# A change to a kernel

A Trainium2 kernel in Tile. Each change is traced through the code before it is run; then its result is given, and at the end why.

## The inputs

From the reference program:

~~~python
D_MODEL = 2048
BATCH = 1
SEQ = 512
DEPTH = 1
PLE_DIM = 256
A_HEADS = 16
A_KV_GROUPS = 4
A_REP = A_HEADS // A_KV_GROUPS
HEAD_DIM = 64
A_WIDTH = A_HEADS * HEAD_DIM
A_KV_WIDTH = A_KV_GROUPS * HEAD_DIM
CMP_LEN = 32
CMP_STRIDE = 16
CMP_RATIO = CMP_LEN // CMP_STRIDE
SEL_BLOCK = 64
SEL_TOP_N = 16
WINDOW = 512
Q_BLOCK = 128
FORCE_BONUS = 1000.0
B_WIDTH = D_MODEL // 2
B_GROUPS = 8
B_GROUP_DIM = B_WIDTH // B_GROUPS
B_CHUNK = 128
N_BRANCHES = 2
NEG = -1e30
EPS = 1e-6
IN_SPLITS = [A_WIDTH,
             6 * A_KV_WIDTH,
             3 * A_HEADS,
             A_WIDTH,
             2 * B_WIDTH,
             B_WIDTH,
             N_BRANCHES * D_MODEL]
IN_WIDTH = int(sum(IN_SPLITS))
SPLIT_IDX = [int(c) for c in np.cumsum(IN_SPLITS)[:-1]]
kernel_name = "hybrid_nsa_gmlp_gated_block"
_drawn_inputs = setup_inputs
def setup_inputs(seed: int = 0) -> dict:
    key = jax.random.key(seed)
    ks = jax.random.split(key, 24)
    f32 = jnp.float32
    nrm = lambda k, shape, sc: jax.random.normal(k, shape, f32) * sc
    L = DEPTH
    return {
        "x": nrm(ks[0], (BATCH, SEQ, D_MODEL), 1.0),
        "p": nrm(ks[1], (DEPTH, BATCH, SEQ, PLE_DIM), 1.0),
        "norm_g": 1.0 + nrm(ks[2], (L, D_MODEL), 0.05),
        "w_in": nrm(ks[3], (L, D_MODEL, IN_WIDTH), D_MODEL ** -0.5),
        "cmp_pe_k": nrm(ks[4], (L, CMP_LEN, HEAD_DIM), 0.1),
        "cmp_w1_k": nrm(ks[5], (L, CMP_LEN, HEAD_DIM, HEAD_DIM), (CMP_LEN * HEAD_DIM) ** -0.5),
        "cmp_w2_k": nrm(ks[6], (L, HEAD_DIM, HEAD_DIM), HEAD_DIM ** -0.5),
        "cmp_pe_v": nrm(ks[7], (L, CMP_LEN, HEAD_DIM), 0.1),
        "cmp_w1_v": nrm(ks[8], (L, CMP_LEN, HEAD_DIM, HEAD_DIM), (CMP_LEN * HEAD_DIM) ** -0.5),
        "cmp_w2_v": nrm(ks[9], (L, HEAD_DIM, HEAD_DIM), HEAD_DIM ** -0.5),
        "ln_v_g": 1.0 + nrm(ks[10], (L, B_WIDTH), 0.05),
        "ln_v_b": nrm(ks[11], (L, B_WIDTH), 0.02),
        "sgu_w": nrm(ks[12], (L, B_GROUPS, B_CHUNK, B_CHUNK), B_CHUNK ** -0.5),
        "sgu_b": 1.0 + nrm(ks[13], (L, B_GROUPS, B_CHUNK), 0.05),
        "w_up_a": nrm(ks[14], (L, A_WIDTH, D_MODEL), A_WIDTH ** -0.5),
        "w_up_b": nrm(ks[15], (L, B_WIDTH, D_MODEL), B_WIDTH ** -0.5),
        "w_out": nrm(ks[16], (L, D_MODEL, D_MODEL), D_MODEL ** -0.5),
        "w_ple": nrm(ks[17], (L, PLE_DIM, D_MODEL), PLE_DIM ** -0.5),
        "w_ple_gate": nrm(ks[18], (L, D_MODEL, D_MODEL), D_MODEL ** -0.5),
        "final_g": 1.0 + nrm(ks[19], (D_MODEL,), 0.05),
    }
def setup_inputs(seed=0):
    import zlib
    import numpy as np
    out = dict(_drawn_inputs(seed))
    spreads = {}
    factors = {'norm_g': 2.693,
     'cmp_pe_k': 8.0,
     'cmp_w1_k': 4.451,
     'cmp_w2_k': 4.421,
     'cmp_pe_v': 21.044,
     'ln_v_g': 8.0,
     'ln_v_b': 33.621,
     'sgu_b': 6.026}
    for name, (base, spread) in spreads.items():
        noise = np.random.default_rng([zlib.crc32(name.encode()), seed]).standard_normal(out[name].shape)
        drawn = base * np.exp(spread * noise) if base else spread * noise
        out[name] = __import__('jax').numpy.asarray(drawn.astype(out[name].dtype))
    for name, factor in factors.items():
        out[name] = (out[name] * factor).astype(out[name].dtype)
    return out
~~~

## The kernel

This version passes the check below.

~~~python
import math
from collections import deque
from contextlib import ExitStack
import numpy as np
import concourse.bass as bass
import concourse.tile as tile
from concourse import mybir
from concourse._compat import with_exitstack
from concourse.masks import make_identity
F32 = mybir.dt.float32
F32R = mybir.dt.float32r
BF16 = mybir.dt.bfloat16
AF = mybir.ActivationFunctionType
ALU = mybir.AluOpType
AX = mybir.AxisListType
PSUM = bass.MemoryType.PSUM
P = 128
S = 512
D = 2048
TT = S // P
KT = D // P
HEADS = 16
GROUPS = 4
HD = 64
NCMP = 32
EPS = 1e-6
MASKED = -3.0e32
C_Q, C_KV, C_G, C_ZA, C_UV, C_ZB, C_M = 0, 1024, 2560, 2608, 3632, 5680, 6704
SLOPE = [float(v) for v in np.power(
    np.float32(2.0), -8.0 * np.arange(1, HEADS + 1, dtype=np.float32) / HEADS).astype(np.float32)]
class Job:
    def __init__(self, name, kind, w, c0, cols, kt, act, evac, banks=None, tail=0):
        self.name, self.kind, self.w, self.c0, self.cols, self.kt = name, kind, w, c0, cols, kt
        self.act, self.evac, self.banks, self.tail = act, evac, banks, tail
        self.per_sub = max(1, 512 // cols)
        self.per_load = 2 * self.per_sub
@with_exitstack
def kernel_body(ctx: ExitStack, tc: tile.TileContext, x, p, norm_g, w_in,
                      pe_k, w1_k, w2_k, pe_v, w1_v, w2_v, ln_g, ln_b, sgu_w, sgu_b,
                      w_up_a, w_up_b, w_out, w_ple, w_ple_gate, final_g, out):
    nc = tc.nc
    x, out = x[0], out[0]
    p = p[0, 0]
    norm_g, w_in, ln_g, ln_b, sgu_w, sgu_b = norm_g[0], w_in[0], ln_g[0], ln_b[0], sgu_w[0], sgu_b[0]
    pe_k, w1_k, w2_k, pe_v, w1_v, w2_v = pe_k[0], w1_k[0], w2_k[0], pe_v[0], w1_v[0], w2_v[0]
    w_up_a, w_up_b, w_out, w_ple, w_ple_gate = w_up_a[0], w_up_b[0], w_out[0], w_ple[0], w_ple_gate[0]
    ctx.enter_context(tc.manual_schedule())
    const = ctx.enter_context(tc.tile_pool(name="const", bufs=1))
    stream = ctx.enter_context(tc.tile_pool(name="stream", bufs=3))
    acts = ctx.enter_context(tc.tile_pool(name="acts", bufs=1))
    psum = ctx.enter_context(tc.tile_pool(name="psum", bufs=2, space=PSUM))
    def bank(kind, name):
        return psum.tile([P, 512], F32, tag=kind, name=name)
    ident = const.tile([P, P], F32, name="ident")
    make_identity(nc, ident)
    eps_t = const.tile([P, 1], F32, name="eps_t")
    nc.gpsimd.memset(eps_t, EPS)
    warm = const.tile([P, 1], F32, name="warm")
    nc.scalar.activation(warm, eps_t, AF.Sqrt)
    ph_act = ExitStack()
    actp = ph_act.enter_context(tc.tile_pool(name="actp", bufs=1, side="right"))
    act_h = actp.tile([P, KT, S], F32R, name="act_h")
    act_l = actp.tile([P, KT, S], F32R, name="act_l")
    ob_h = acts.tile([P, 8, S], F32R, name="ob_h")
    ob_l = acts.tile([P, 8, S], F32R, name="ob_l")
    deferred = []
    def flush():
        todo = list(deferred)
        deferred.clear()
        for f in todo:
            f()
    def high(hi, src, scale=None):
        if scale is None:
            nc.scalar.copy(hi, src)
        else:
            nc.scalar.mul(hi, src, scale)
    def low(hi, lo, src, scale=None):
        if scale is None:
            nc.vector.tensor_tensor(out=lo, in0=src, in1=hi.bitcast(F32), op=ALU.subtract)
        else:
            nc.vector.scalar_tensor_tensor(out=lo, in0=src, scalar=scale, in1=hi.bitcast(F32),
                                           op0=ALU.mult, op1=ALU.subtract)
    def split(hi, lo, src, scale=None, later=False):
        high(hi, src, scale)
        if later:
            deferred.append(lambda: low(hi, lo, src, scale))
        else:
            low(hi, lo, src, scale)
    jobs, subs, loads = [], [], []
    background = deque()
    def add_job(job):
        first = 0
        while first < job.kt:
            n = min(job.per_load, job.kt - first)
            loads.append((job, first, n))
            for k in range(first, first + n, job.per_sub):
                subs.append((job, k, min(job.per_sub, first + n - k), len(loads) - 1))
            first += n
        jobs.append(job)
    raw, parts = {}, {}
    state = {"loads": 0, "high": 0, "low": 0}
    def load_to(i):
        while state["loads"] <= min(i, len(loads) - 1):
            job, k0, n = loads[state["loads"]]
            t = stream.tile([P, n, job.cols], F32, tag="raw", name="raw")
            nc.sync.dma_start(t, job.w[k0 * P:(k0 + n) * P, job.c0:job.c0 + job.cols]
                              .rearrange("(k p) c -> p k c", p=P))
            raw[state["loads"]] = (t, k0)
            state["loads"] += 1
    def split_to(i):
        while state["high"] <= min(i + 1, len(subs) - 1):
            job, k, n, li = subs[state["high"]]
            load_to(li + 1)
            t, k0 = raw[li]
            if k >= job.kt - job.tail:
                hi = f_tiles["th"][:, k - job.kt + job.tail:][:, :n]
            else:
                hi = stream.tile([P, n, job.cols], F32R, tag="hi", name="hi", bufs=4)
            src = t[:, k - k0:k - k0 + n]
            high(hi, src)
            parts[state["high"]] = [hi, None, src]
            state["high"] += 1
        while state["low"] <= min(i, len(subs) - 1):
            job, k, n, li = subs[state["low"]]
            pt = parts[state["low"]]
            if k >= job.kt - job.tail:
                pt[1] = f_tiles["tl"][:, k - job.kt + job.tail:][:, :n]
            else:
                pt[1] = stream.tile([P, n, job.cols], F32R, tag="lo", name="lo")
            low(*pt)
            state["low"] += 1
    done = set()
    def gemm():
        si = 0
        for job in jobs:
            if job.kind == "T":
                ps = bank("g", "ps_" + job.name)
            else:
                ps = [bank(b, f"ps_{job.name}{t}") for t, b in enumerate(job.banks)]
            k = 0
            while k < job.kt - job.tail:
                flush()
                split_to(si + 2 + (k if job.tail else 0))
                for _ in range(2):
                    if background:
                        background.popleft()()
                n = subs[si][2]
                hi, lo, _ = parts.pop(si)
                for j in range(n):
                    ah, al = job.act(k)
                    st, sp = k == 0, k == job.kt - 1
                    if job.kind == "T":
                        nc.tensor.matmul(ps, hi[:, j], ah, start=st, stop=False)
                        nc.tensor.matmul(ps, hi[:, j], al, start=False, stop=False)
                        nc.tensor.matmul(ps, lo[:, j], ah, start=False, stop=sp)
                        yield
                    else:
                        for t in range(TT):
                            o, sl = ps[t][:, :job.cols], slice(t * P, t * P + P)
                            nc.tensor.matmul(o, ah[:, sl], hi[:, j], start=st, stop=False)
                            nc.tensor.matmul(o, ah[:, sl], lo[:, j], start=False, stop=False)
                            nc.tensor.matmul(o, al[:, sl], hi[:, j], start=False, stop=sp)
                            if t < TT - 1:
                                yield
                        if not sp:
                            yield
                    k += 1
                si += 1
            if job.tail:
                split_to(si + job.tail - 1)
                wt = [parts.pop(si + i) for i in range(job.tail)]
                si += job.tail
                for t in range(TT):
                    sl = slice(t * P, t * P + P)
                    for i, (hi, lo, _) in enumerate(wt):
                        ah, al = job.act(k + i)
                        nc.tensor.matmul(ps[t], ah[:, sl], hi[:, 0], start=False, stop=False)
                        nc.tensor.matmul(ps[t], ah[:, sl], lo[:, 0], start=False, stop=False)
                        nc.tensor.matmul(ps[t], al[:, sl], hi[:, 0], start=False, stop=i == job.tail - 1)
                        yield
                    job.evac(ps, t)
            else:
                job.evac(ps)
            done.add(job.name)
            yield
    run = None
    def fill(n):
        for _ in range(n):
            if next(run, None) is None and False:
                return
    def finish(name):
        while name not in done:
            next(run)
        flush()
    ph_ab = ExitStack()
    mid = ph_ab.enter_context(tc.tile_pool(name="mid", bufs=1))
    ph_o = ExitStack()
    o32 = None
    def h_act(k):
        return act_h[:, k], act_l[:, k]
    vt = mid.tile([P, 2, TT, GROUPS, 2 * HD], F32R, name="vt")
    gates = mid.tile([P, TT, 48], F32, name="gates")
    kc_h = mid.tile([P, GROUPS, NCMP], F32R, name="kc_h")
    kc_l = mid.tile([P, GROUPS, NCMP], F32R, name="kc_l")
    vc = mid.tile([P, GROUPS, HD], F32, name="vc")
    def kk(b, g):
        return g * 2 + b
    def evac_k(b, a):
        def f(ps):
            g0, g1 = kk(b, 2 * a), kk(b, 2 * a + 1)
            lo_r, up_r = slice(0, 64), slice(64, 128)
            for dst, srow, g in ((lo_r, lo_r, g0), (up_r, up_r, g1), (up_r, lo_r, g0), (lo_r, up_r, g1)):
                nc.scalar.copy(ob_h[dst, g], ps[srow])
            for dst, srow, g in ((lo_r, lo_r, g0), (up_r, up_r, g1), (up_r, lo_r, g0), (lo_r, up_r, g1)):
                nc.vector.tensor_tensor(out=ob_l[dst, g], in0=ps[srow], in1=ob_h[srow, g].bitcast(F32),
                                        op=ALU.subtract)
        return f
    def evac_v(b):
        def f(ps):
            for t in range(TT):
                src = ps[t][:, :256].rearrange("p (g d) -> p g d", g=GROUPS)
                split(vt[:, b, t, :, 0:HD], vt[:, b, t, :, HD:], src)
                if b == 1:
                    nc.scalar.activation(gates[:, t], ps[t][:, 256:304], AF.Tanh, scale=0.5)
                    nc.vector.tensor_scalar(out=gates[:, t], in0=gates[:, t], scalar1=1.0, scalar2=0.5,
                                            op0=ALU.add, op1=ALU.mult)
        return f
    qs = {}
    def evac_q(ft):
        def f(ps):
            for hh in range(2):
                h = 2 * ft + hh
                sc = 0.125 / SLOPE[h]
                q = mid.tile([P, S], F32R, tag="qs", name=f"qs{h}", bufs=6)
                a = slice(64 * hh, 64 * hh + 64)
                b = slice(64 - 64 * hh, 128 - 64 * hh)
                split(q[a], q[b], ps[a], sc, later=True)
                qs[h] = q
        return f
    half_done = set()
    tmp_pool = {}
    def put_o(ft, sl, t):
        if (ft, sl.start) in half_done:
            nc.gpsimd.tensor_tensor(out=o32[:, ft, sl], in0=o32[:, ft, sl], in1=t, op=ALU.mult)
        else:
            nc.gpsimd.tensor_copy(o32[:, ft, sl], t)
            half_done.add((ft, sl.start))
    def evac_za(ft):
        def f(ps):
            t = tmp_pool["p"].tile([P, S], F32, tag="zt", name="zt", bufs=tmp_pool["n"])
            nc.scalar.activation(t, ps, AF.Tanh, scale=0.5)
            def gate():
                nc.vector.scalar_tensor_tensor(out=t, in0=t, scalar=1.0, in1=ps, op0=ALU.add, op1=ALU.mult)
                for sl in (slice(256, 512), slice(0, 256)):
                    put_o(ft, sl, t[:, sl])
            deferred.append(gate)
        return f
    xs, ys = ("g", "g", "s", "s"), ("t", "t", "o", "o")
    vs_b, vw_b = ("t", "t", "s", "s"), ("o", "o", "t", "t")
    tok = {}
    def evac_c(which, a):
        def f(ps):
            t = tok[which]
            g0, g1 = 2 * a, 2 * a + 1
            nc.scalar.copy(t[0:64, g0, 1:513], ps[0:64])
            nc.vector.tensor_copy(t[64:128, g1, 0:512], ps[64:128])
            nc.scalar.copy(t[64:128, g0, 0:512], ps[0:64])
            nc.vector.tensor_copy(t[0:64, g1, 1:513], ps[64:128])
        return f
    for a in range(2):
        add_job(Job(f"kc{a}", "T", w_in, C_KV + 128 * a, 128, KT, h_act, evac_c("k", a)))
    for a in range(2):
        add_job(Job(f"vc{a}", "T", w_in, C_KV + 256 + 128 * a, 128, KT, h_act, evac_c("v", a)))
    for b, c in ((0, 512), (1, 1024)):
        for a in range(2):
            add_job(Job(f"k{b}{a}", "T", w_in, C_KV + c + 128 * a, 128, KT, h_act, evac_k(b, a)))
    add_job(Job("vs", "N", w_in, C_KV + 768, 256, KT, h_act, evac_v(0), vs_b))
    add_job(Job("vw", "N", w_in, C_KV + 1280, 304, KT, h_act, evac_v(1), vw_b))
    def q_job(ft):
        add_job(Job(f"q{ft}", "T", w_in, C_Q + 128 * ft, 128, KT, h_act, evac_q(ft)))
    def z_job(ft):
        add_job(Job(f"za{ft}", "T", w_in, C_ZA + 128 * ft, 128, KT, h_act, evac_za(ft)))
    for s in "q0 q1 z0 q2 q3 z1 z2 q4 q5 z3 q6 q7 z4 z5 z6 z7".split():
        (q_job if s[0] == "q" else z_job)(int(s[1]))
    phase_b_units = 16 * 14
    c_tiles = {}
    def evac_vn(c):
        def f(ps):
            vn, st = c_tiles["vn"], c_tiles["st"]
            for t in range(TT):
                nc.scalar.activation(vn[:, t, 512 * c:512 * c + 512], ps[t], AF.Gelu_apprx_tanh)
                nc.vector.bn_stats(st[:, t, c], vn[:, t, 512 * c:512 * c + 512])
        return f
    def evac_u(ft):
        def f(ps):
            nc.scalar.activation(c_tiles["uz"][:, ft], ps, AF.Gelu_apprx_tanh)
        return f
    def evac_zb(ft):
        def f(ps):
            uz = c_tiles["uz"]
            t = tmp_pool["p"].tile([P, S], F32, tag="zt", name="zt", bufs=tmp_pool["n"])
            nc.scalar.activation(t, ps, AF.Tanh, scale=0.5)
            nc.vector.scalar_tensor_tensor(out=t, in0=t, scalar=1.0, in1=ps, op0=ALU.add, op1=ALU.mult)
            nc.vector.tensor_tensor(out=t, in0=t, in1=uz[:, ft], op=ALU.mult)
            split(ob_h[:, ft], ob_l[:, ft], t, 0.5)
        return f
    for c in range(2):
        add_job(Job(f"vn{c}", "N", w_in, C_UV + 1024 + 512 * c, 512, KT, h_act, evac_vn(c), (vs_b, vw_b)[c]))
    for ft in range(8):
        add_job(Job(f"u{ft}", "T", w_in, C_UV + 128 * ft, 128, KT, h_act, evac_u(ft)))
    for ft in range(8):
        add_job(Job(f"zb{ft}", "T", w_in, C_ZB + 128 * ft, 128, KT, h_act, evac_zb(ft)))
    oa = {}
    def oa_act(k):
        return oa["h"][:, k], oa["l"][:, k]
    def ob_act(k):
        return ob_h[:, k], ob_l[:, k]
    merge_tiles = {}
    def evac_gate(f, n):
        def e(ps):
            t = tmp_pool["p"].tile([P, S], F32, tag=f"sig{n}", name=f"sig{n}")
            nc.scalar.activation(t, ps, AF.Tanh, scale=0.5)
            merge_tiles[n] = t
            if f == KT - 1 and n == 1:
                for i in range(KT - 1):
                    background.append(merged_split(i))
        return e
    split_done = set()
    def merged_split(f):
        def e():
            split(act_h[:, f], act_l[:, f], merge_tiles["m"][:, f], 0.5)
            split_done.add(f)
            if len(split_done) == KT:
                for tt in range(TT):
                    nc.gpsimd.dma_start(x2[:, tt], x[tt * P:tt * P + P])
        return e
    def evac_up(f, n):
        def e(ps):
            t = merge_tiles[n]
            nc.vector.scalar_tensor_tensor(out=t, in0=t, scalar=1.0, in1=ps, op0=ALU.add, op1=ALU.mult)
            if n == 1:
                nc.gpsimd.tensor_tensor(out=merge_tiles["m"][:, f], in0=merge_tiles[0], in1=t, op=ALU.add)
                if f == KT - 1:
                    background.append(merged_split(f))
        return e
    for f in range(KT):
        add_job(Job(f"ma{f}", "T", w_in, C_M + 128 * f, 128, KT, h_act, evac_gate(f, 0)))
        add_job(Job(f"mb{f}", "T", w_in, C_M + D + 128 * f, 128, KT, h_act, evac_gate(f, 1)))
        add_job(Job(f"ua{f}", "T", w_up_a, 128 * f, 128, 8, oa_act, evac_up(f, 0)))
        add_job(Job(f"ub{f}", "T", w_up_b, 128 * f, 128, 8, ob_act, evac_up(f, 1)))
    def merged_act(k):
        while k not in split_done:
            background.popleft()()
        return act_h[:, k], act_l[:, k]
    def evac_out(cg):
        def e(ps):
            while len(split_done) < KT:
                background.popleft()()
            for t in range(TT):
                sl = x2[:, t, 512 * cg:512 * cg + 512]
                nc.vector.tensor_tensor(out=sl, in0=sl, in1=ps[t], op=ALU.add)
        return e
    add_job(Job("pl0", "N", w_ple, 0, 512, 2, lambda k: p_act(k), lambda ps: evac_ple(0)(ps), ys))
    for cg in range(4):
        add_job(Job(f"wo{cg}", "N", w_out, 512 * cg, 512, KT, merged_act, evac_out(cg), (xs, ys)[cg % 2]))
    def x2_act(k):
        return (oa["h"], oa["l"])[0][:, k] if k < 8 else ob_h[:, k - 8], \
            oa["l"][:, k] if k < 8 else ob_l[:, k - 8]
    f_tiles = {}
    def p_act(k):
        return f_tiles["ph"][:, k], f_tiles["pl"][:, k]
    def evac_ple(cg):
        def e(ps):
            t = f_tiles["pool"].tile([P, TT, 512], F32, tag="ple", name="ple")
            for i in range(TT):
                nc.scalar.copy(t[:, i], ps[i])
            f_tiles["ple"] = t
        return e
    def ple_add(cg, t, sg):
        nc.vector.scalar_tensor_tensor(out=sg, in0=sg, scalar=1.0, in1=f_tiles["ple"][:, t],
                                       op0=ALU.add, op1=ALU.mult)
        sl = x2[:, t, 512 * cg:512 * cg + 512]
        nc.vector.scalar_tensor_tensor(out=sl, in0=sg, scalar=0.5, in1=sl, op0=ALU.mult, op1=ALU.add)
        return sl
    def evac_ple_gate(cg):
        def e(ps):
            sg = [f_tiles["pool"].tile([P, 512], F32, tag="sg", name="sg", bufs=4) for _ in range(TT)]
            for t in range(TT):
                nc.scalar.activation(sg[t], ps[t], AF.Tanh, scale=0.5)
            for t in range(TT):
                sl = ple_add(cg, t, sg[t])
                def squares(t=t, sl=sl):
                    nc.scalar.activation(sg[t], sl, AF.Square, accum_out=f_tiles["ss"][:, t, cg:cg + 1])
                    nc.gpsimd.tensor_tensor(out=sl, in0=sl, in1=f_tiles["fg"][:, 512 * cg:512 * cg + 512], op=ALU.mult)
                background.append(squares)
        return e
    def evac_last(ps, t):
        ss, fg = f_tiles["ss"], f_tiles["fg"]
        sg = f_tiles["pool"].tile([P, 512], F32, tag="sg", name="sg", bufs=4)
        nc.scalar.activation(sg, ps[t], AF.Tanh, scale=0.5)
        if t == TT - 1:
            nc.scalar.activation(warm, eps_t, AF.Sqrt)
        sl = ple_add(3, t, sg)
        nc.scalar.activation(sg, sl, AF.Square, accum_out=ss[:, t, 3:4])
        if t == 0:
            return
        first = 0 if t == 1 else t
        r = f_tiles["pool"].tile([P, 2, 2], F32, tag="rs", name="rs")
        w = t + 1 - first
        nc.vector.tensor_reduce(out=r[:, 0, :w], in_=ss[:, first:t + 1], axis=AX.X, op=ALU.add)
        nc.scalar.activation(r[:, 1, :w], r[:, 0, :w], AF.Sqrt, bias=eps_t, scale=1.0 / D)
        nc.vector.reciprocal(r[:, 0, :w], r[:, 1, :w])
        for i in range(first, t + 1):
            rs = r[:, 0, i - first:i - first + 1]
            nc.vector.tensor_scalar(out=x2[:, i, :1536], in0=x2[:, i, :1536], scalar1=rs, scalar2=None, op0=ALU.mult)
            nc.vector.scalar_tensor_tensor(out=x2[:, i, 1536:], in0=x2[:, i, 1536:], scalar=rs, in1=fg[:, 1536:],
                                           op0=ALU.mult, op1=ALU.mult)
            nc.sync.dma_start(out[i * P:i * P + P], x2[:, i])
        if t == TT - 2:
            nc.scalar.activation(warm, eps_t, AF.Tanh)
    for cg in range(4):
        if cg:
            add_job(Job(f"pl{cg}", "N", w_ple, 512 * cg, 512, 2, p_act, evac_ple(cg), ys))
        add_job(Job(f"pg{cg}", "N", w_ple_gate, 512 * cg, 512, KT, x2_act,
                    evac_ple_gate(cg) if cg < 3 else evac_last, xs, tail=0 if cg < 3 else 8))
    run = gemm()
    with tc.tile_pool(name="xin", bufs=4, side="right") as xin:
        xt = [xin.tile([P, D], F32, tag="xt", name=f"xt{t}") for t in range(TT)]
        gb = xin.tile([P, D], F32, name="gb", bufs=1)
        nc.sync.dma_start(xt[0], x[0:P])
        nc.sync.dma_start(gb, bass.AP(tensor=norm_g.tensor, offset=norm_g.offset, ap=[[0, P], [1, D]]))
        for t in range(1, TT):
            nc.sync.dma_start(xt[t], x[t * P:t * P + P])
        load_to(1)
        def normalise(t):
            sq = xin.tile([P, D], BF16, tag="sq", name="sq", bufs=1)
            st = xin.tile([P, 2], F32, tag="st", name="st")
            nc.scalar.activation(sq, xt[t], AF.Square, accum_out=st[:, 0:1])
            nc.scalar.activation(st[:, 1:2], st[:, 0:1], AF.Sqrt, bias=eps_t, scale=1.0 / D)
            nc.vector.reciprocal(st[:, 0:1], st[:, 1:2])
            nc.vector.scalar_tensor_tensor(out=xt[t], in0=xt[t], scalar=st[:, 0:1], in1=gb,
                                           op0=ALU.mult, op1=ALU.mult)
        normalise(0)
        for t in range(TT):
            if t + 1 < TT:
                normalise(t + 1)
            else:
                split_to(1)
            for kg in range(4):
                b = bank("st"[kg % 2], "ps_x")
                for j in range(4):
                    k = 4 * kg + j
                    nc.tensor.transpose(b[:, j * P:j * P + P], xt[t][:, k * P:k * P + P], ident)
                bv = b.rearrange("p (k t) -> p k t", k=4)
                split(act_h[:, 4 * kg:4 * kg + 4, t * P:t * P + P], act_l[:, 4 * kg:4 * kg + 4, t * P:t * P + P], bv)
    orow = ph_o.enter_context(tc.tile_pool(name="orow", bufs=1, side="right"))
    o32 = orow.tile([P, 8, S], F32, name="o32")
    b0 = mid.tile([P, S], F32, name="b0")
    c0 = mid.tile([P, TT, NCMP], F32, name="c0")
    cm = mid.tile([P, NCMP], F32, name="cm")
    nc.gpsimd.iota(b0, pattern=[[1, S]], base=-384, channel_multiplier=-1, allow_small_or_imprecise_dtypes=True)
    nc.gpsimd.affine_select(out=b0, in_=b0, pattern=[[-1, S]], compare_op=ALU.is_ge, fill=MASKED,
                            base=384, channel_multiplier=1)
    nc.gpsimd.iota(c0, pattern=[[-P, TT], [16, NCMP]], base=31, channel_multiplier=-1,
                   allow_small_or_imprecise_dtypes=True)
    nc.gpsimd.affine_select(out=c0, in_=c0, pattern=[[P, TT], [-16, NCMP]], compare_op=ALU.is_ge, fill=MASKED,
                            base=-31, channel_multiplier=1)
    nc.gpsimd.memset(cm, 1.0)
    nc.gpsimd.affine_select(out=cm, in_=cm, pattern=[[-16, NCMP]], compare_op=ALU.is_ge, fill=0.0,
                            base=-31, channel_multiplier=1)
    with tc.tile_pool(name="cmp", bufs=1) as cmp:
        w1t, w2t, pet = {}, {}, {}
        for n, w1, w2, pe in (("k", w1_k, w2_k, pe_k), ("v", w1_v, w2_v, pe_v)):
            w1t[n] = cmp.tile([P, 16, HD], F32, name="w1" + n)
            nc.gpsimd.dma_start(w1t[n], w1.rearrange("l d e -> (l d) e").rearrange("(m p) e -> p m e", p=P))
            w2t[n] = cmp.tile([HD, 2, HD], F32, name="w2" + n)
            pet[n] = cmp.tile([NCMP, 2, HD], F32, name="pe" + n)
            for i in range(2):
                nc.gpsimd.dma_start(w2t[n][:, i], w2)
                nc.gpsimd.dma_start(pet[n][:, i], pe)
            tok[n] = cmp.tile([P, GROUPS, 546], F32, name="tok" + n)
            nc.gpsimd.memset(tok[n][:, :, 512:546], 0.0)
            nc.gpsimd.memset(tok[n][:, :, 0:1], 0.0)
        finish("kc1")
        for n in "kv":
            b = bank("t", "ps_pe")
            nc.tensor.transpose(b[:, :NCMP], pet[n].rearrange("l i d -> l (i d)"), ident[:NCMP, :NCMP])
            nc.vector.tensor_copy(tok[n][0:64, 0, 513:545], b[0:64, :NCMP])
            nc.vector.tensor_copy(tok[n][64:128, 0, 512:544], b[64:128, :NCMP])
        finish("vc1")
        hid = {}
        def hidden(n):
            b = bank("o", "ps_hid")
            o = b[:HD, :132].rearrange("p (g n) -> p g n", g=GROUPS)
            for m in range(16):
                nc.tensor.matmul(o, w1t[n][:, m], tok[n][:, :, 1 + 2 * m:2 + 2 * m + 512:16],
                                 start=m == 0, stop=m == 15)
                if m % 4 == 3:
                    fill(1)
            c = cmp.tile([HD, 1], F32, name="c" + n)
            nc.vector.tensor_copy(c, b[:HD, 32:33])
            y = cmp.tile([HD, GROUPS, NCMP], F32, name="y" + n)
            nc.vector.tensor_scalar(out=y, in0=o[:, :, :NCMP], scalar1=c, scalar2=None, op0=ALU.add)
            t = cmp.tile([HD, GROUPS, NCMP], F32, name="t" + n)
            nc.scalar.activation(t, y, AF.Tanh, scale=0.5)
            nc.vector.scalar_tensor_tensor(out=y, in0=t, scalar=1.0, in1=y, op0=ALU.add, op1=ALU.mult)
            if n == "k":
                h = cmp.tile([HD, GROUPS, NCMP], F32, name="hidk")
                nc.vector.tensor_scalar(out=h, in0=y, scalar1=0.5, scalar2=None, op0=ALU.mult)
            else:
                h = cmp.tile([HD, GROUPS, 4, NCMP], F32, name="hidv")
                for r in range(4):
                    nc.vector.tensor_scalar(out=h[:, :, r], in0=y, scalar1=0.5, scalar2=None, op0=ALU.mult)
            hid[n] = h
        fill(4)
        hidden("k")
        fill(6)
        hidden("v")
        fill(6)
        b = bank("o", "ps_kc")
        nc.tensor.matmul(b[:, :128], w2t["k"].rearrange("e i f -> e (i f)"),
                         hid["k"].rearrange("e g n -> e (g n)"), start=True, stop=True)
        split(kc_h, kc_l, b[:, :128].rearrange("p (g n) -> p g n", g=GROUPS))
        b = bank("o", "ps_vc")
        for g in range(GROUPS):
            nc.tensor.matmul(b[:, g * HD:g * HD + HD], hid["v"][:, g].rearrange("e r n -> e (r n)"),
                             w2t["v"][:, 0], start=True, stop=True)
        nc.vector.tensor_copy(vc, b[:, :256].rearrange("p (g d) -> p g d", g=GROUPS))
        finish("q1")
    ph_b = ph_ab.enter_context(ExitStack())
    att = ph_b.enter_context(tc.tile_pool(name="att", bufs=1))
    tmp_pool.update(p=att, n=1)
    kcp = att.tile([P, 2, 224], F32R, name="kcp")
    vcb = att.tile([P, 2, P], F32, name="vcb")
    nc.vector.memset(kcp.bitcast(F32), 0.0)
    nc.gpsimd.memset(vcb, 0.0)
    slots = []
    for ft in range(8):
        slots += [(ft, 3, (0,)), (ft, 3, (1,)), (ft, 2, (0,)), (ft, 2, (1,)), (ft, 1, (0, 1)), (ft, 0, (0, 1))]
    prob, obank, oc_t, pct_t = {}, {}, {}, {}
    MOVE = {}
    def scores(s):
        ft, i, br = slots[s]
        finish(f"q{ft}")
        g, n = ft // 2, (i + 1) * P
        st = att.tile([P, 2, 2, 2], F32, tag="st", name="st", bufs=6)
        pts = []
        for hh in range(2):
            h = 2 * ft + hh
            b = bank("s", "ps_s")
            q = qs[h][:, i * P:i * P + P]
            o = b[:, :len(br) * n].rearrange("p (b n) -> p b n", b=len(br))
            s0 = kk(br[0], g)
            nc.tensor.matmul(o, q, ob_h[:, s0:s0 + len(br), :n], start=True, stop=False)
            nc.tensor.matmul(o, q, ob_l[:, s0:s0 + len(br), :n], start=False, stop=True)
            pt = att.tile([P, S], F32, tag="prob", name="prob", bufs=6)
            for j in range(len(br)):
                nc.vector.tensor_tensor_reduce(
                    out=pt[:, j * n:j * n + n], in0=o[:, j], in1=b0[:, 512 - n:], scale=-SLOPE[h], scalar=3.0e38,
                    op0=ALU.add, op1=ALU.min, accum_out=st[:, 0, j, hh:hh + 1])
            pts.append(pt)
        def exps():
            for hh in range(2):
                for j in range(len(br)):
                    sl = pts[hh][:, j * n:j * n + n]
                    nc.scalar.activation(sl, sl, AF.Exp, bias=st[:, 0, j, hh:hh + 1], scale=-1.0,
                                         accum_out=st[:, 1, j, hh:hh + 1])
        deferred.append(lambda: deferred.append(exps))
        prob[s] = (pts, st)
    def weigh(s):
        ft, i, br = slots[s]
        n, nb = (i + 1) * P, len(br)
        pts, st = prob[s]
        nc.vector.reciprocal(st[:, 1, :nb], st[:, 1, :nb])
        gv = gates[:, i].rearrange("p (b h) -> p b h", b=3)[:, 1 + br[0]:1 + br[0] + nb, 2 * ft:2 * ft + 2]
        nc.vector.tensor_tensor(out=st[:, 0, :nb], in0=st[:, 1, :nb], in1=gv, op=ALU.mult)
        for hh in range(2):
            for j in range(nb):
                sl = pts[hh][:, j * n:j * n + n]
                nc.vector.tensor_scalar(out=sl, in0=sl, scalar1=st[:, 0, j, hh:hh + 1], scalar2=None, op0=ALU.mult)
    def blocks(s):
        ft, i, br = slots[s]
        if i == 0:
            return [[(0, 0), (1, 0)]]
        res = []
        for j in range(len(br)):
            ks = list(range(i + 1))
            for a in range(0, len(ks), 2):
                res.append([(j, k) for k in ks[a:a + 2]])
        return res
    moved = {}
    def transpose_probs(s, bi):
        ft, i, br = slots[s]
        n = (i + 1) * P
        pts, _ = prob[s]
        bl = blocks(s)[bi]
        b = bank("t", "ps_t")
        for e, (j, k) in enumerate(bl):
            for hh in range(2):
                c = j * n + k * P
                nc.tensor.transpose(b[:, (2 * e + hh) * P:(2 * e + hh + 1) * P], pts[hh][:, c:c + P], ident)
        w = 256 * len(bl)
        hi = att.tile([P, S], F32R, tag="pth", name="pth", bufs=3)
        lo = att.tile([P, S], F32R, tag="ptl", name="ptl", bufs=3)
        split(hi[:, :w], lo[:, :w], b[:, :w], later=True)
        moved[s, bi] = (hi, lo)
    def values(s, bi):
        ft, i, br = slots[s]
        g = ft // 2
        bl = blocks(s)
        hi, lo = moved.pop((s, bi))
        if i % 2 == 1 and br[0] == 0 and bi == 0:
            obank[ft, i // 2] = bank("o", "ps_o")
        o = obank[ft, i // 2][:, (i % 2) * 256:(i % 2) * 256 + 256]
        for e, (j, k) in enumerate(bl[bi]):
            w = vt[:, br[j], k, g]
            first = br[j] == 0 and bi == 0 and e == 0
            last = br[j] == 1 and bi == len(bl) - 1 and e == len(bl[bi]) - 1
            nc.tensor.matmul(o, w, hi[:, e * 256:e * 256 + 256], start=first, stop=False)
            nc.tensor.matmul(o, w, lo[:, e * 256:e * 256 + 256], start=False, stop=last)
        if i % 2 == 0 and br[-1] == 1 and bi == len(bl) - 1:
            fold(ft, i // 2)
    def fold(ft, hf):
        o = obank.pop((ft, hf)).rearrange("p (i h q) -> p i h q", i=2, h=2)
        t = att.tile([P, S], F32, tag="zt", name="fold")[:, :256].rearrange("p (i q) -> p i q", i=2)
        sl = slice(256 * hf, 256 * hf + 256)
        nc.scalar.copy(t[0:64], o[64:128, :, 0])
        nc.scalar.copy(t[64:128], o[0:64, :, 1])
        def add():
            nc.vector.tensor_tensor(out=t[0:64], in0=t[0:64], in1=o[0:64, :, 0], op=ALU.add)
            nc.vector.tensor_tensor(out=t[64:128], in0=t[64:128], in1=o[64:128, :, 1], op=ALU.add)
            tf = t.rearrange("p i q -> p (i q)")
            nc.gpsimd.tensor_tensor(out=tf, in0=tf, in1=oc_t[ft][:, sl], op=ALU.add)
            put_o(ft, sl, tf)
        deferred.append(add)
    def cmp_keys(g):
        for j, t in ((0, kc_h), (1, kc_l)):
            nc.gpsimd.tensor_copy(kcp[:, j, 96:128], t[:, g].bitcast(F32))
    def cmp_scores(g):
        for ft in (2 * g, 2 * g + 1):
            finish(f"q{ft}")
        b = bank("s", "ps_c")
        for r in range(4):
            for j in range(2):
                nc.tensor.matmul(b, kcp[:, j, 96 - 32 * r:224 - 32 * r], qs[4 * g + r],
                                 start=r == 0 and j == 0, stop=r == 3 and j == 1)
        t = att.tile([P, S], F32, tag="ct", name="ct")
        nc.scalar.copy(t, b)
        pct_t["s"] = t
    def cmp_softmax(g):
        b = bank("s", "ps_c")
        for i in range(TT):
            nc.tensor.transpose(b[:, i * P:i * P + P], pct_t["s"][:, i * P:i * P + P], ident)
        c = att.tile([P, TT, 4, NCMP], F32, tag="ct", name="cs")
        st = att.tile([P, 2, TT, 4], F32, tag="cst", name="cst", bufs=2)
        nc.scalar.copy(c, b.rearrange("p (i r n) -> p i r n", i=TT, r=4))
        def exps():
            for r in range(4):
                nc.scalar.activation(c[:, :, r], c[:, :, r], AF.Exp, scale=SLOPE[4 * g + r])
        def shift():
            nc.vector.tensor_tensor(out=c, in0=c, in1=c0.unsqueeze(2).to_broadcast([P, TT, 4, NCMP]), op=ALU.add)
            nc.vector.tensor_reduce(out=st[:, 0], in_=c, axis=AX.X, op=ALU.max)
            nc.vector.tensor_tensor(out=c, in0=c, in1=st[:, 0].unsqueeze(3).to_broadcast([P, TT, 4, NCMP]),
                                    op=ALU.subtract)
            deferred.append(exps)
        deferred.append(shift)
        pct_t["c"] = (c, st)
    def cmp_weigh(g):
        c, st = pct_t["c"]
        nc.vector.tensor_reduce(out=st[:, 0], in_=c, axis=AX.X, op=ALU.add)
        nc.vector.reciprocal(st[:, 0], st[:, 0])
        nc.vector.tensor_tensor(out=st[:, 1], in0=st[:, 0], in1=gates[:, :, 4 * g:4 * g + 4], op=ALU.mult)
        nc.gpsimd.tensor_tensor(out=c, in0=c, in1=st[:, 1].unsqueeze(3).to_broadcast([P, TT, 4, NCMP]), op=ALU.mult)
        nc.gpsimd.tensor_tensor(out=c[:, 0], in0=c[:, 0], in1=cm.unsqueeze(1).to_broadcast([P, 4, NCMP]), op=ALU.mult)
    def cmp_transpose(g):
        c, _ = pct_t["c"]
        b = bank("s", "ps_c")
        for i in range(TT):
            nc.tensor.transpose(b[:, i * P:i * P + P], c[:, i].rearrange("p r n -> p (r n)"), ident)
        t = att.tile([P, S], F32, tag="pct", name="pct")
        nc.scalar.copy(t, b)
        pct_t["p"] = t
        for r in range(4):
            nc.gpsimd.tensor_copy(vcb[32 * r:32 * r + 32, r // 2, (r % 2) * HD:(r % 2) * HD + HD],
                                  vc[32 * r:32 * r + 32, g])
    def cmp_values(ft):
        b = bank("s", "ps_c")
        nc.tensor.matmul(b, vcb[:, ft % 2], pct_t["p"], start=True, stop=True)
        t = att.tile([P, S], F32, tag="oc", name="oc")
        nc.scalar.copy(t, b)
        oc_t[ft] = t
    off_pe = (cmp_keys, cmp_weigh, weigh)
    cmp_keys(0)
    for f in (cmp_scores, cmp_softmax, cmp_weigh, cmp_transpose):
        fill(5)
        flush()
        f(0)
    n = len(slots)
    credit, per_period = 0.0, (phase_b_units - 20) / (n + 0.5)
    for s in range(n + 3):
        events = []
        if s < n:
            ft, j = slots[s][0], s % 6
            events.append((scores, s))
        if 1 <= s <= n:
            events.append((weigh, s - 1))
        tq = [(transpose_probs, s - 2, bi) for bi in range(len(blocks(s - 2)))] if 2 <= s <= n + 1 else []
        vq = [(values, s - 3, bi) for bi in range(len(blocks(s - 3)))] if s >= 3 else []
        events += tq[:1] + vq[:1]
        if s < n:
            if ft % 2 == 1 and ft < 7 and j == 3:
                events.append((cmp_keys, (ft + 1) // 2))
            if ft % 2 == 1 and ft < 7 and j == 5:
                events.append((cmp_scores, (ft + 1) // 2))
            if ft % 2 == 0 and ft > 0 and j in (0, 1, 3):
                events.append(({0: cmp_softmax, 1: cmp_weigh, 3: cmp_transpose}[j], ft // 2))
            if j == (3 if ft % 2 else 4):
                events.append((cmp_values, ft))
        events += tq[1:] + vq[1:]
        share = per_period / sum(e[0] not in off_pe for e in events)
        for e in events:
            if e[0] not in off_pe:
                flush()
            e[0](*e[1:])
            if e[0] not in off_pe:
                credit += share
                fill(int(credit))
                credit -= int(credit)
    finish("za7")
    flush()
    ph_ab.close()
    oap = ctx.enter_context(tc.tile_pool(name="oap", bufs=1))
    oa["h"] = oap.tile([P, 8, S], F32R, name="oa_h")
    oa["l"] = oap.tile([P, 8, S], F32R, name="oa_l")
    for ft in range(8):
        background.append(lambda ft=ft: split(oa["h"][:, ft], oa["l"][:, ft], o32[:, ft], 0.5))
    with tc.tile_pool(name="mlp", bufs=1) as mlp:
        vn = mlp.tile([P, TT, 1024], F32, name="vn")
        st = mlp.tile([P, TT, 2, 6], F32, name="bst")
        ws = mlp.tile([P, 8, P], F32, name="ws")
        bs = mlp.tile([P, 8, P], F32, name="bs")
        tri = mlp.tile([P, P], F32, name="tri")
        c_tiles.update(vn=vn, st=st)
        nc.sync.dma_start(ws, sgu_w.rearrange("g t s -> t g s"))
        nc.sync.dma_start(bs, bass.AP(tensor=sgu_b.tensor, offset=sgu_b.offset, ap=[[0, P], [P, 8], [1, P]]))
        nc.gpsimd.memset(tri, 1.0)
        nc.gpsimd.affine_select(out=tri, in_=tri, pattern=[[1, P]], compare_op=ALU.is_ge, fill=0.0,
                                base=0, channel_multiplier=-1)
        fill(16)
        for hf in range(2):
            b = bank("o", "ps_w")
            for j in range(4):
                nc.tensor.transpose(b[:, j * P:j * P + P], ws[:, 4 * hf + j], ident)
            nc.vector.tensor_tensor(out=ws[:, 4 * hf:4 * hf + 4], in0=b.rearrange("p (g t) -> p g t", g=4),
                                    in1=tri.unsqueeze(1).to_broadcast([P, 4, P]), op=ALU.mult)
        while background:
            fill(4)
        ph_o.close()
        with tc.tile_pool(name="uzp", bufs=1) as uzp:
            uz = uzp.tile([P, 8, S], F32, name="uz")
            c_tiles["uz"] = uz
            tmp_pool.update(p=uzp, n=2)
            mv = uzp.tile([P, TT, 2], F32, name="mv")
            sd = uzp.tile([P, TT], F32, name="sd")
            zt0 = uzp.tile([P, S], F32, tag="zt", name="zt0", bufs=2)
            nc.gpsimd.memset(zt0[:, 0:1], 0.0)
            with tc.tile_pool(name="lnp", bufs=1) as lnp:
                lg = lnp.tile([P, 1024], F32, name="lg")
                lb = lnp.tile([P, 1024], F32, name="lb")
                for t, src in ((lg, ln_g), (lb, ln_b)):
                    nc.sync.dma_start(t, bass.AP(tensor=src.tensor, offset=src.offset, ap=[[0, P], [1, 1024]]))
                finish("vn1")
                for t in range(TT):
                    nc.vector.bn_aggr(mv[:, t], st[:, t])
                nc.scalar.activation(sd, mv[:, :, 1], AF.Sqrt, bias=eps_t)
                nc.vector.reciprocal(sd, sd)
                for t in range(TT):
                    nc.vector.tensor_scalar(out=vn[:, t], in0=vn[:, t], scalar1=mv[:, t, 0:1], scalar2=sd[:, t:t + 1],
                                            op0=ALU.subtract, op1=ALU.mult)
                    nc.gpsimd.tensor_tensor(out=vn[:, t], in0=vn[:, t], in1=lg, op=ALU.mult)
                    nc.gpsimd.tensor_tensor(out=vn[:, t], in0=vn[:, t], in1=lb, op=ALU.add)
            for g in range(8):
                finish(f"u{g}")
                if g < 2:
                    continue
                for gg in ((0, 1, 2) if g == 2 else (g,)):
                    b = bank("st"[gg % 2], "ps_sv")
                    for c in range(TT):
                        nc.tensor.matmul(b[:, c * P:c * P + P], vn[:, c, gg * P:gg * P + P], ws[:, gg],
                                         start=True, stop=True)
                    sv = vn[:, :, gg * P:gg * P + P]
                    nc.vector.tensor_tensor(out=sv, in0=b.rearrange("p (c t) -> p c t", c=TT),
                                            in1=bs[:, gg].unsqueeze(1).to_broadcast([P, TT, P]), op=ALU.add)
                    nc.gpsimd.tensor_tensor(out=uz[:, gg].rearrange("p (c t) -> p c t", c=TT),
                                            in0=uz[:, gg].rearrange("p (c t) -> p c t", c=TT), in1=sv, op=ALU.mult)
                    fill(3)
            finish("zb7")
    mp = ctx.enter_context(tc.tile_pool(name="mp", bufs=1))
    m32 = mp.tile([P, KT, S], F32, name="m32")
    merge_tiles["m"] = m32
    x2 = m32.rearrange("p f t -> p (f t)").rearrange("p (t c) -> p t c", t=TT)
    fp = ctx.enter_context(tc.tile_pool(name="fp", bufs=1))
    f_tiles["ph"] = fp.tile([P, 2, S], F32R, name="ph")
    f_tiles["pl"] = fp.tile([P, 2, S], F32R, name="pl")
    f_tiles["ss"] = fp.tile([P, TT, 4], F32, name="ss")
    with tc.tile_pool(name="sigp", bufs=2) as sigp:
        tmp_pool["p"] = sigp
        p_nat = sigp.tile([P, TT, 256], F32, name="p_nat", bufs=1)
        nc.gpsimd.dma_start(p_nat, p.rearrange("(t p) c -> p t c", p=P))
        finish("ua8")
        for j in range(2):
            b = bank("o", "ps_p")
            for t in range(TT):
                nc.tensor.transpose(b[:, t * P:t * P + P], p_nat[:, t, j * P:j * P + P], ident)
            split(f_tiles["ph"][:, j], f_tiles["pl"][:, j], b)
        finish(f"ub{KT - 1}")
    ple0 = ctx.enter_context(tc.tile_pool(name="ple0", bufs=1))
    f_tiles["pool"] = ple0
    free_banks = {0: "gs", 1: "to", 2: "gs", 3: "to"}
    for cg in range(4):
        finish(f"wo{cg}")
        if cg == 3:
            ph_act.close()
            fq = f_tiles["pool"] = ctx.enter_context(tc.tile_pool(name="fq", bufs=2))
            fg = f_tiles["fg"] = fq.tile([P, D], F32, name="fg", bufs=1)
            nc.gpsimd.dma_start(fg, bass.AP(tensor=final_g.tensor, offset=final_g.offset, ap=[[0, P], [1, D]]))
            f_tiles["th"] = fq.tile([P, 8, 512], F32R, name="th", bufs=1)
            f_tiles["tl"] = fq.tile([P, 8, 512], F32R, name="tl", bufs=1)
        fill(6)
        for j in range(4):
            k = 4 * cg + j
            b = bank(free_banks[cg][j % 2], "ps_x2")
            for t in range(TT):
                nc.tensor.transpose(b[:, t * P:t * P + P], x2[:, t, k * P:k * P + P], ident)
            h, l = x2_act(k)
            split(h, l, b)
            if cg < 3:
                fill(4)
            else:
                fill(8)
    finish("pg3")
_INS = ["x", "p", "norm_g", "w_in", "cmp_pe_k", "cmp_w1_k", "cmp_w2_k", "cmp_pe_v", "cmp_w1_v", "cmp_w2_v",
        "ln_v_g", "ln_v_b", "sgu_w", "sgu_b", "w_up_a", "w_up_b", "w_out", "w_ple", "w_ple_gate", "final_g"]
_OUTS = [((1, 512, 2048), "float32")]
def kernel(**inputs):
    import concourse.bacc as _bacc
    from concourse.bass_utils import run_bass_kernel_spmd as _run
    nc = _bacc.Bacc("TRN2", target_bir_lowering=False, num_devices=1)
    arrays, args = {}, []
    for name in _INS:
        a = np.ascontiguousarray(inputs[name])
        arrays[f"in_{name}_dram"] = a
        args.append(nc.dram_tensor(f"in_{name}_dram", a.shape, mybir.dt.from_np(a.dtype), kind="ExternalInput").ap())
    for i, (shape, dtype) in enumerate(_OUTS):
        dt = mybir.dt.from_np(np.dtype(dtype))
        args.append(nc.dram_tensor(f"out_{i}_dram", shape, dt, kind="ExternalOutput").ap())
    with tile.TileContext(nc) as tc:
        kernel_body(tc, *args)
    r = _run(nc, [arrays], core_ids=[0])
    return r.results[0]["out_0_dram"]
~~~

## The check

Each version is built for the chip and then run in the instruction-level simulator with its race detector on. The run must end, and the outputs must be finite and agree with the reference within bounds. A version can fail by a data race, a semaphore race, a deadlock, NaN or inf, wrong values, a read of memory that it has not written, or a refusal by the build. The simulator fills memory that was never written with NaN and refuses most reads of bytes that still belong to an earlier tile. Tile gives a tile its slot at its first write; tiles of one tag take their slots in the order in which the code first writes them, while other ready work may be reordered; a deadlock over slots is found when the kernel is built.

## Change 1, to the kernel above

~~~diff
--- before.py
+++ after.py
@@ -153,7 +153,8 @@
                         nc.tensor.matmul(ps, hi[:, j], ah, start=st, stop=False)
                         nc.tensor.matmul(ps, hi[:, j], al, start=False, stop=False)
                         nc.tensor.matmul(ps, lo[:, j], ah, start=False, stop=sp)
-                        yield
+                        if not sp:
+                            yield
                     else:
                         for t in range(TT):
                             o, sl = ps[t][:, :job.cols], slice(t * P, t * P + P)
@@ -180,6 +181,7 @@
                         yield
                     job.evac(ps, t)
             else:
+                flush()
                 job.evac(ps)
             done.add(job.name)
             yield
@@ -280,7 +282,7 @@
         add_job(Job(f"q{ft}", "T", w_in, C_Q + 128 * ft, 128, KT, h_act, evac_q(ft)))
     def z_job(ft):
         add_job(Job(f"za{ft}", "T", w_in, C_ZA + 128 * ft, 128, KT, h_act, evac_za(ft)))
-    for s in "q0 q1 z0 q2 q3 z1 z2 q4 q5 z3 q6 q7 z4 z5 z6 z7".split():
+    for s in "q0 q1 z0 q2 q3 z1 q4 q5 z2 z3 q6 q7 z4 z5 z6 z7".split():
         (q_job if s[0] == "q" else z_job)(int(s[1]))
     phase_b_units = 16 * 14
     c_tiles = {}
@@ -692,11 +694,11 @@
     off_pe = (cmp_keys, cmp_weigh, weigh)
     cmp_keys(0)
     for f in (cmp_scores, cmp_softmax, cmp_weigh, cmp_transpose):
-        fill(5)
+        fill(4)
         flush()
         f(0)
     n = len(slots)
-    credit, per_period = 0.0, (phase_b_units - 20) / (n + 0.5)
+    credit, per_period = 0.0, (phase_b_units - 16) / (n + 0.5)
     for s in range(n + 3):
         events = []
         if s < n:
~~~

### Trace

1. The diff, hunk by hunk.
   - A "T" job's last `yield` in its k loop becomes `if not sp: yield`, so the job takes fewer generator steps.
   - A `flush()` goes before `job.evac(ps)` in the non-tail branch. It touches deferred reads of PSUM banks and of tags such as "zt", "prob" and "pth".
   - The order becomes `q3 z1 q4 q5 z2 z3 q6`. It touches tag "qs" (6 buffers) and "zt" (1 buffer).
   - `fill(5)` becomes `fill(4)`, four times.
   - `per_period` becomes `(phase_b_units - 16) / (n + 0.5)`. Together these set how far `gemm()` runs inside the attention loop, and so who holds banks "g", "t", "s" and "o".

2. Step count of a job. KT = 16, so k = 0..14 yield once each. At k = 15 `sp` is true, no yield occurs, and the code goes through `flush()`, `job.evac(ps)` and `done.add` to the final `yield`. That is 16 steps against 17 before. The 14 jobs after q1 (z0 to z7, q2 to q7) take 224 steps, formerly 238.

3. The added `flush()`. Can it run a deferred closure too early? Each closure is appended after the instructions that produce its operands, so running it sooner in program order shortens the holds on what it reads. For "zt", `fold` defers `add` on its tile, and the flush places that `add` before `evac_za` writes the next "zt" tile, which is what a single buffer needs. `exps` sits behind two flushes, and `weigh` comes a period later, after several. Closed.

4. Tag "qs": does an early q4 or q5 write wait for a slot whose readers are issued later? After `finish("q1")` the position is 0, and the four `fill(4)` give 16. Then per_period = 208/48.5 = 4.2887.
   - q3 ends at 48, in s=7; it needs h0 and h1, last read by scores at s=5.
   - q4 ends at 80, in s=14; it needs h2 and h3, last read at s=11.
   - q5 ends at 96, in s=18; it needs q2's tiles, last read at s=17, while `cmp_scores(1)` was at s=11.
   - q6 ends at 144, in s=29; q3's tiles are last read at s=23.
   - q7 ends at 160, in s=33; q4's are last read at s=29.

   Every reader is issued first, and `finish(f"q{ft}")` never has to advance the generator. Closed.

5. The order of z2 and z3 against `fold`: `put_o` copies on the first arrival and multiplies on the second, for each half. The product does not depend on which comes first.

6. Does the loop stay inside the 224 steps? It has n + 3 = 51 periods, and each spends 4.2887, since every period has at least one event outside `off_pe`. The sum is 218.7, so the position reaches 234, ten past the end of za7. The old numbers gave 20 + 214 + 1 = 235 of 238, the 1 from `finish("q5")` in s=23, so za7 was never passed. Overrun enters job "vn0", with banks `vs_b` = t, t, s, s.

7. Where the overrun falls. At the end of s=47, 205.86 is spent. Period s=48 has four counted events: transposes and values of slots 46 and 45, two blocks each, at 1.072 apiece. The spent sum passes 209.07 and then 210.14. Position 225 runs vn0's first matmuls into `ps[0]`, and position 226 those into `ps[1]`. Both are tag "t", and tag "t" has two buffers. These take over the banks of slot 46's transposes once the deferred `low` has read them.

8. Then s=49 begins with `transpose_probs, 47, 0`, which calls `bank("t", "ps_t")` and writes it by a transpose. Can a "t" slot come free? `ps[0]` and `ps[1]` are held until `evac_vn` reads them, and that is issued in step 64 of vn0. Those later matmuls are behind the waiting transpose in TensorE's program; the Trainium skill's TensorE page states that matmuls start and complete in program order. So the transpose waits for an evacuation that waits for matmuls behind it.

9. Could reordering rescue this? `evac_vn` writes `c_tiles["vn"]`, allocated only after `finish("za7")` and `ph_ab.close()`, and tiles of tag "t" are first written in code order. Moving the vn0 matmuls ahead would also break the order set by `tc.manual_schedule()`. No printed line frees a "t" bank sooner.

10. Weighing. The flush, the qs order and the gating order hold. The step budget does not: vn0 takes both "t" banks before slot 47's transpose asks for one, by fixed Python counts on every schedule. The forecast is a slot deadlock, found at build.

Verdict before the run: it deadlocks (chance of passing: 4 in 100).

### Result

The version deadlocked.

~~~text
DeadlockException: Deadlock detected!
Tile ps_t_5023 (needed by I-5024, InstMatmult from kernel.py::603) is waiting for a slot of tag 't' of pool 'psum' (bufs=2); all of that tag's slots are held by ps_vn00_4997, ps_vn01_4998.
If the tiles on a line above must be live at the same time, raise bufs= for their tag or give some of them another tag.
  line 859, in kernel: with tile.TileContext(nc) as tc:
~~~

## Trying a fix

Steps 6 to 8 found it: `ps_t_5023` is slot 47's transpose bank, and its two holders `ps_vn00_4997` and `ps_vn01_4998` are vn0's first banks. One repair is to keep 51 periods within 208 steps; changing the divisor `(n + 0.5)` does that at its source, leaving the change's other lines intact.

~~~diff
--- before.py
+++ after.py
@@ -699,5 +699,5 @@
         f(0)
     n = len(slots)
-    credit, per_period = 0.0, (phase_b_units - 16) / (n + 0.5)
+    credit, per_period = 0.0, (phase_b_units - 16) / (n + 3)
     for s in range(n + 3):
         events = []
~~~

Now 51 periods of 208/51 = 4.078 steps end at 16 + 208 = 224, za7's last yield, so vn0 takes no bank; rounding can only leave a step to `finish("za7")`. The risk is a late q job whose `finish` adds steps. The tightest is `cmp_scores(3)` at s=35, after three of six shares: 142.75 + 2.04 = 144.78, position 160, exactly q7's end. Later q writes only relax "qs". A hidden second fault remains possible. Chance of passing: 90 in 100.

The patched version passed the check.

The pass confirms that vn0's banks no longer stand in the way of slot 47's transpose and that no second fault lay hidden for the check. It does not prove each kept hunk alone, and the patched version was not run on a chip. The patch cures the fault and keeps everything that the change altered, the 16 in `per_period` included; the divisor it replaces stood there before the change. It gives up only gemm steps inside the loop. No other printed place needs mending.

## Why change 1 failed

The deciding rule is that a tile first written inside the loop holds its slot until its last reader, so a third tile of a tag with `bufs=2` cannot start when both holders' readers wait for work issued behind it in its engine's fixed order. It comes from the tile pool's rules and the code's order. Before the change, the 14 jobs had 238 steps and the position stopped at 235, so spare steps hid that `n + 0.5` is smaller than the 51 periods.

On a chip. The build stops while the instructions are being ordered, so no program exists and nothing reaches a chip.

The trace in hindsight. Steps 6 to 8 hold and decided the case, and the message names the tiles they predicted. The recount of step 4 holds too (q3 in s=7, q4 in 14, q5 in 18, q6 in 29, q7 in 33). Step 9's remark about `tc.manual_schedule()` rests on an unprinted meaning, though the verdict stands without it. The patched version keeps the added `flush()`, the shorter jobs and the new job order, so the check has no objection to them together.

To carry over. When a change alters how many times a generator yields, recount the steps of every job it feeds and compare them with the steps taken before the loop plus the steps per period multiplied by the real number of loop trips (`n + 3` here, not `n + 0.5`), to see whether the next job's PSUM tiles get written inside the loop.
